# A change to a kernel

A Trainium2 kernel in Tile. Each change is traced through the code before it is run; then its result is given, and at the end why.

## The inputs

From the reference program:

~~~python
D_MODEL = 1024
BATCH = 1
SEQ = 512
DEPTH = 2
N_A = DEPTH // 2
N_B = DEPTH - N_A
CONV_WIDTH = 31
N_HEADS = 8
HEAD_DIM = 64
V_DIM = 2 * HEAD_DIM
QK_WIDTH = 2 * N_HEADS * HEAD_DIM
V_WIDTH = N_HEADS * V_DIM
N_BUCKETS = 32
MAX_DISTANCE = 128
Q_BLOCK = 128
N_EXPERTS = 16
N_GROUPS = 4
EXPERTS_PER_GROUP = N_EXPERTS // N_GROUPS
TOP_K = 2
D_EXPERT = 512
ALPHA = (2.0 * DEPTH) ** 0.25
BETA = (8.0 * DEPTH) ** -0.25
LN_EPS = 1e-5
kernel_name = "yoco_conformer_diffattn_grouped_moe"
_drawn_inputs = setup_inputs
def setup_inputs(seed: int = 0) -> dict:
    key = jax.random.key(seed)
    ks = jax.random.split(key, 32)
    nrm = jax.random.normal
    D, f32 = D_MODEL, jnp.float32
    w_kv_k = nrm(ks[9], (D, QK_WIDTH), f32) * D ** -0.5
    w_kv_v = nrm(ks[10], (D, V_WIDTH), f32) * D ** -0.5 * BETA
    return {
        "x": nrm(ks[0], (BATCH, SEQ, D), f32),
        "a_w_pw1": nrm(ks[1], (N_A, D, 2 * D), f32) * D ** -0.5,
        "a_b_pw1": 0.02 * nrm(ks[2], (N_A, 2 * D), f32),
        "a_w_dw": nrm(ks[3], (N_A, CONV_WIDTH, D), f32) * CONV_WIDTH ** -0.5,
        "a_b_dw": 0.02 * nrm(ks[4], (N_A, D), f32),
        "a_ln_g": 1.0 + 0.02 * nrm(ks[5], (N_A, D), f32),
        "a_ln_b": 0.02 * nrm(ks[6], (N_A, D), f32),
        "a_w_pw2": nrm(ks[7], (N_A, D, D), f32) * D ** -0.5 * BETA,
        "a_b_pw2": 0.02 * nrm(ks[8], (N_A, D), f32),
        "w_kv": jnp.concatenate([w_kv_k, w_kv_v], axis=1),
        "b_w_q": nrm(ks[11], (N_B, D, QK_WIDTH), f32) * D ** -0.5,
        "b_lambda": 0.1 * nrm(ks[12], (N_B, 4, HEAD_DIM), f32),
        "b_subln_g": 1.0 + 0.02 * nrm(ks[13], (N_B, V_DIM), f32),
        "b_w_o": nrm(ks[14], (N_B, V_WIDTH, D), f32) * V_WIDTH ** -0.5 * BETA,
        "rel_bias": 0.5 * nrm(ks[15], (N_BUCKETS, N_HEADS), f32),
        "ln_mix_g": 1.0 + 0.02 * nrm(ks[16], (DEPTH, D), f32),
        "ln_mix_b": 0.02 * nrm(ks[17], (DEPTH, D), f32),
        "ln_ffn_g": 1.0 + 0.02 * nrm(ks[18], (DEPTH, D), f32),
        "ln_ffn_b": 0.02 * nrm(ks[19], (DEPTH, D), f32),
        "router_w": nrm(ks[20], (D, N_EXPERTS), f32) * D ** -0.5,
        "router_bias": 0.01 * nrm(ks[21], (N_EXPERTS,), f32),
        "moe_w_gate": nrm(ks[22], (DEPTH, N_EXPERTS, D, D_EXPERT), f32) * D ** -0.5,
        "moe_w_up": nrm(ks[23], (DEPTH, N_EXPERTS, D, D_EXPERT), f32) * D ** -0.5,
        "moe_w_down": nrm(ks[24], (DEPTH, N_EXPERTS, D_EXPERT, D), f32) * D_EXPERT ** -0.5 * BETA,
    }
def setup_inputs(seed=0):
    import zlib
    import numpy as np
    out = dict(_drawn_inputs(seed))
    spreads = {}
    factors = {'a_b_pw1': 3.638, 'b_subln_g': 4.482}
    for name, (base, spread) in spreads.items():
        noise = np.random.default_rng([zlib.crc32(name.encode()), seed]).standard_normal(out[name].shape)
        drawn = base * np.exp(spread * noise) if base else spread * noise
        out[name] = __import__('jax').numpy.asarray(drawn.astype(out[name].dtype))
    for name, factor in factors.items():
        out[name] = (out[name] * factor).astype(out[name].dtype)
    return out
~~~

## The kernel

This version passes the check below. Parts that the changes do not touch are left out, as marked.

~~~python
import math
from contextlib import ExitStack
import numpy as np
import concourse.bass as bass
import concourse.tile as tile
from concourse import mybir
from concourse._compat import with_exitstack
F32 = mybir.dt.float32
F32R = mybir.dt.float32r
F16 = mybir.dt.float16
I32 = mybir.dt.int32
AF = mybir.ActivationFunctionType
ALU = mybir.AluOpType
AX = mybir.AxisListType
PSUM = bass.MemoryType.PSUM
DRAM = bass.MemoryType.DRAM
P = 128
D = 1024
T = 512
NT = T // P
KC = D // P
TAPS = 31
HEADS = 8
E = 16
NG = 4
F = 512
EPS = 1e-5
ALPHA = 4.0 ** 0.25
LAM0 = 0.8 - 0.6 * math.exp(-0.3 * 1)
BIG = 1.0e30
MAX_EXTRA = 7
RAW = 4
PE_CHUNKS = (5, 6, 7)
C_ID, C_TRI, C_IOTA, C_TID, C_REV, C_EXP, C_T16 = 0, 128, 256, 384, 388, 404, 420
C_W = 676
L_REL = 384
def shape_constants():
# ... lines 38 to 52 left out
    oh = np.zeros((33, L_REL), np.float32)
# ... lines 54 to 61 left out
def trunk(ctx: ExitStack, tc, x, a_w_pw1, a_b_pw1, a_w_dw, a_b_dw, a_ln_g, a_ln_b, a_w_pw2, a_b_pw2,
# ... lines 63 to 66 left out
    V, A, G, S, PE = nc.vector, nc.scalar, nc.gpsimd, nc.sync, nc.tensor
    uid = [0]
    def nm(s):
        uid[0] += 1
        return f"{s}_{uid[0]}"
    cp = ctx.enter_context(tc.tile_pool(name="cp", bufs=1))
# ... lines 73 to 75 left out
    def psum_plan(**tags):
        pst.close()
        p = pst.enter_context(tc.tile_pool(name=nm("ps"), bufs=1, space=PSUM, reuse_waits="tile"))
# ... lines 79 to 81 left out
    dr = ctx.enter_context(tc.tile_pool(name="dr", bufs=1, space=DRAM))
    def pbank(tag, shape):
        p, n = psum[tag]
        return p.tile(shape, F32, tag=tag, name=nm(tag), bufs=n)
    def bank(shape):
        return pbank("mm", shape)
    def tbank(shape):
        return pbank("tp", shape)
    psum_plan(mm=6, tp=2)
    def piece(src, shape):
        raw = ring.tile(shape, F32, tag="raw", name=nm("raw"), bufs=RAW)
        S.dma_start(raw, src)
        hi = ring.tile(shape, F32R, tag="hi", name=nm("hi"))
        lo = ring.tile(shape, F32R, tag="lo", name=nm("lo"))
        A.activation(hi, raw, AF.Copy)
        V.tensor_tensor(lo, raw, hi.bitcast(F32), op=ALU.subtract)
        return hi, lo
    def split(hi, lo, src):
        A.activation(hi, src, AF.Copy)
        V.tensor_tensor(lo, src, hi.bitcast(F32), op=ALU.subtract)
    def dense_pieces(w, c0):
        v = w[:, c0:c0 + 512].rearrange("(h j p) c -> h p j c", h=2, p=P)
        return [piece(v[h], [P, 4, 512]) for h in range(2)]
    def mm3(acc, sh, sl, mh, ml, first, last):
        PE.matmul(acc, sh, mh, start=first, stop=False)
# ... lines 107 to 113 stand in the diff
    cs = cp.tile([P, C_W - P], F32, name="cs")
    G.dma_start(cs, cst[:, P:C_W])
    tid = cs[:, C_TID - P:C_TID - P + NT]
    rev = cs[:, C_REV - P:C_REV - P + E]
    eidx = cs[:, C_EXP - P:C_EXP - P + E]
    mhalf = cp.tile([P, 8], F32, name="mhalf")
    V.memset(mhalf, -0.5)
    ones = cp.tile([P, P], F32, name="ones")
    V.memset(ones, 1.0)
    ones16 = cp.tile([P, P], F16, name="ones16")
    V.memset(ones16, 1.0)
    tri16 = cp.tile([P, P], F16, name="tri16")
# ... lines 126 to 131 stand in the diff
        t = cp.tile([P, 8], F32, tag="rs_t", name=nm("rs_t"), bufs=4)
        if scale is None:
            V.tensor_scalar(t[:, :n], var, EPS, None, op0=ALU.add)
        else:
            V.tensor_scalar(t[:, :n], var, scale, EPS, op0=ALU.mult, op1=ALU.add)
        G.tensor_tensor(dst, t[:, :n], mhalf[:, :n], op=ALU.pow)
    def layer_norm(r, g_bc, b_bc):
        st = cp.tile([P, 2, 6], F32, tag="ln_st", name=nm("ln_st"), bufs=4)
        for h in range(2):
            V.bn_stats(st[:, h], r[:, h * 512:(h + 1) * 512])
        mv = cp.tile([P, 2], F32, tag="ln_mv", name=nm("ln_mv"), bufs=4)
# ... lines 143 to 150 stand in the diff
        return t
    def transpose_tokens(dsts, src, strided):
        v = src.rearrange("t (p j) -> t j p", j=KC) if strided else src.rearrange("t (j p) -> t j p", p=P)
        for h in range(2):
            pt = tbank([P, 4, P])
            for j in range(4):
                PE.transpose(pt[:, j], v[:, 4 * h + j], ident)
# ... lines 158 to 173 stand in the diff
        sel = t4("sel", [P, NT, E])
        V.tensor_tensor(sel, aff, rb[:, None, :].to_broadcast([P, NT, E]), op=ALU.add)
        s5 = sel.rearrange("p t (g a b) -> p (t g) a b", g=NG, a=2)
        mx = t4("gmx", [P, NT * NG, 2])
        mn = t4("gmn", [P, NT * NG, 2])
        V.tensor_tensor(mx, s5[:, :, :, 0], s5[:, :, :, 1], op=ALU.max)
        V.tensor_tensor(mn, s5[:, :, :, 0], s5[:, :, :, 1], op=ALU.min)
# ... lines 181 to 213 stand in the diff
        PE.matmul(pc[:, 0:NT], tri16, msk, start=True, stop=False)
# ... lines 215 to 240 stand in the diff
        for k in (2, 3):
            V.tensor_scalar(nb2, cnt, float(k * P), None, op0=ALU.is_gt)
            V.tensor_tensor(nb, nb, nb2, op=ALU.add)
        nx = t4("nx", [P, 1])
# ... lines 245 to 270 stand in the diff
                                     in_offset=bass.IndirectOffsetOnAxis(ap=ixcol, axis=0),
                                     bounds_check=T - 1, oob_is_err=False)
                return xg
            def transposed(xg):
                xh = mp.tile([P, KC, P], F32R, tag="xgh", name=nm("xgh"))
                xl = mp.tile([P, KC, P], F32R, tag="xgl", name=nm("xgl"))
                transpose_tokens(lambda h, pt: split(xh[:, 4 * h:4 * h + 4], xl[:, 4 * h:4 * h + 4], pt), xg, True)
                return xh, xl
# ... lines 279 to 281 left out
            def halves_out(w):
                v = w.rearrange("(p j) d -> p j d", j=4)
                return [piece(v[:, 2 * h:2 * h + 2], [P, 2, D]) for h in range(2)]
            def project(xh, xl, w):
                acc = bank([P, F])
                for h in range(2):
                    wh, wl = w[h]
                    for j in range(4):
# ... lines 290 to 296 stand in the diff
                A.activation(sg, g, AF.Silu)
                u = project(xh, xl, halves_in(wu))
                hh = mp.tile([P, F], F32, tag="hh", name=nm("hh"))
                V.tensor_tensor(hh, sg, u, op=ALU.mult)
                hT = mp.tile([P, 4, P], F32R, tag="hTh", name=nm("hTh"))
                hL = mp.tile([P, 4, P], F32R, tag="hTl", name=nm("hTl"))
                hv = hh.rearrange("t (p j) -> t j p", j=4)
                pt = tbank([P, 4, P])
                for j in range(4):
                    PE.transpose(pt[:, j], hv[:, j], ident)
                split(hT, hL, pt)
                wdp = halves_out(wd)
                y = mp.tile([P, D], F32, tag="y", name=nm("y"))
                accs = [bank([P, 512]) for _ in range(2)]
                for h in range(2):
                    wh, wl = wdp[h]
                    for n in range(2):
                        c = slice(n * 512, (n + 1) * 512)
                        for j in range(2):
# ... lines 316 to 410 stand in the diff
        xt = [m0.tile([P, D], F32, name=f"xt{b}") for b in range(NT)]
        for b in range(NT):
            S.dma_start(xt[b], x[0, P * b:P * (b + 1)])
        xh = m0.tile([P, KC, T], F32R, tag="Ah", name="xh")
        xl = m0.tile([P, KC, T], F32R, tag="Al", name="xl")
        y = m0.tile([P, KC, T], F32, name="yconv")
# ... lines 417 to 423 stand in the diff
                transpose_tokens(lambda h, pt: split(xh[:, 4 * h:4 * h + 4, tsl], xl[:, 4 * h:4 * h + 4, tsl], pt),
                                 xt[b], False)
            h = ma.tile([P, KC, T + TAPS - 1], F32, name="hglu")
            G.memset(h[:, :, 0:TAPS - 1], 0.0)
            for half in range(2):
                wa = dense_pieces(w1, 512 * half)
                if half == 0:
                    vr = ring.tile([41, P], F32, tag="raw", name="vr", bufs=RAW)
                    A.dma_start(vr[0:16], a_b_pw1[0].rearrange("(c p) -> c p", p=P))
                    A.dma_start(vr[16:24], a_b_dw[0].rearrange("(c p) -> c p", p=P))
                    A.dma_start(vr[24:32], a_ln_g[0].rearrange("(c p) -> c p", p=P))
                    A.dma_start(vr[32:40], a_ln_b[0].rearrange("(c p) -> c p", p=P))
                    A.dma_start(vr[40:41], b_subln_g)
                    wr = ring.tile([TAPS, D], F32, tag="raw", name="wr", bufs=RAW)
                    A.dma_start(wr, a_w_dw[0])
# ... lines 439 to 441 left out
                    for q in range(2):
                        pt = tbank([P, 4, 32])
# ... lines 444 to 447 left out
                accs = []
                for cc in range(4):
                    acc = bank([P, T])
                    for k in range(KC):
                        wh, wl = wa[k // 4]
# ... lines 453 to 455 left out
                wg = dense_pieces(w1, D + 512 * half)
                for cc in range(4):
                    c = 4 * half + cc
                    acc = bank([P, T])
                    for k in range(KC):
                        wh, wl = wg[k // 4]
                        sl = slice(cc * P, (cc + 1) * P)
                        mm3(acc, wh[:, k % 4, sl], wl[:, k % 4, sl], xh[:, k], xl[:, k], k == 0, k == KC - 1)
                    sg = ma.tile([P, T], F32, tag="sig", name=nm("sig"), bufs=1)
# ... lines 465 to 474 left out
            for c in PE_CHUNKS:
# ... lines 476 to 478 left out
                acc = bank([P, T])
# ... lines 480 to 499 left out
        with tc.tile_pool(name="m0b", bufs=1, reuse_waits="tile") as mb:
            w2p = [dense_pieces(w2, 512 * n) for n in range(2)]
            g0 = vec_bc(mb, ln_mix_g[0], "g0")
            b0 = vec_bc(mb, ln_mix_b[0], "b0")
            st = cp.tile([P, NT, 2, 6], F32, name="cst6")
            for hf in range(2):
                for b in range(NT):
                    pt = tbank([P, 4, P])
                    for j in range(4):
                        PE.transpose(pt[:, j], y[:, 4 * hf + j, P * b:P * (b + 1)], ident)
                    V.bn_stats(st[:, b, hf], pt)
            mv = cp.tile([P, NT, 2], F32, name="cmv")
            for b in range(NT):
                V.bn_aggr(mv[:, b], st[:, b])
            rs = cp.tile([P, NT], F32, name="crs")
# ... lines 515 to 550 stand in the diff
            rh = mb.tile([33, L_REL], F32, name="rh")
            A.dma_start(rh, relhot)
            for h in range(HEADS):
                rbc = mb.tile([33, P], F32, tag="rbc", name=nm("rbc"), bufs=2)
                V.tensor_scalar(rbc, ones[0:33], rel[:, h:h + 1], None, op0=ALU.mult)
                pb = tbank([P, L_REL])
                PE.matmul(pb, rbc, rh, start=True, stop=True)
                bb = mb.tile([P, L_REL], F32, tag="bb", name=nm("bb"), bufs=2)
                V.tensor_copy(bb, pb)
                S.dma_start(brel[h], bb)
            lam4 = mb.tile([P, 4, 64], F32, name="lam4")
            A.dma_start(lam4, b_lambda[0][None, :, :].to_broadcast([P, 4, 64]))
            lj = mb.tile([P, 64], F32, name="lj")
            l2 = cp.tile([P, 2], F32, name="l2")
            for i in range(2):
                V.tensor_tensor_reduce(lj, lam4[:, 2 * i], lam4[:, 2 * i + 1], 1.0, 0.0, op0=ALU.mult, op1=ALU.add,
                                       accum_out=l2[:, i:i + 1])
            A.activation(l2, l2, AF.Exp)
            nlam = cp.tile([P, 1], F32, name="nlam")
            V.tensor_tensor(nlam, l2[:, 1:2], l2[:, 0:1], op=ALU.subtract)
            V.tensor_scalar(nlam, nlam, -LAM0, None, op0=ALU.add)
# ... lines 572 to 594 stand in the diff
                tsl = slice(P * b, P * (b + 1))
                acc = bank([P, 512])
                for k in range(KC):
# ... lines 598 to 610 stand in the diff
                for cc in range(4):
                    acc = bank([P, T])
                    sl = slice(cc * P, (cc + 1) * P)
                    for k in range(KC):
                        wh, wl = wa[k // 4]
# ... lines 616 to 621 stand in the diff
        wo = [dense_pieces(b_w_o[0], 512 * n) for n in range(2)]
        lg = cp.tile([P, NT, E], F32, tag="lg", name=nm("lg"))
        psum_plan(sc=2, po=1, tp=2, mm=1)
        row = {}
        def scores(i, h):
            tsl = slice(P * i, P * (i + 1))
            nk = P * (i + 1)
            nbias = min(nk, 2 * P)
            bp = 64 * (h % 2)
            if h == 0:
                row[i] = dict(ob=at.tile([P, HEADS, P], F32, tag="ob", name=nm("ob"), bufs=2),
                              ss=cp.tile([P, HEADS], F32, tag="ss", name=nm("ss"), bufs=2))
            sc = pbank("sc", [P, 2, T])
# ... lines 635 to 654 left out
        def turn(i, h):
            u = row[i, h]
            pt = tbank([P, 4, P])
# ... lines 658 to 681 left out
        def close_row(i):
            tsl = slice(P * i, P * (i + 1))
            xr = at.tile([P, D], F32, tag="xr1", name=nm("xr1"), bufs=1)
# ... lines 685 to 687 left out
            def osplit(h, pt):
                d = slice(4 * h, 4 * h + 4)
                A.activation(oh_[:, d], pt, AF.Copy, scale=sub[:, 0:1])
                V.scalar_tensor_tensor(ol_[:, d], pt, sub[:, 0:1], oh_[:, d].bitcast(F32),
                                       op0=ALU.mult, op1=ALU.subtract)
            transpose_tokens(osplit, row[i]["ob"].rearrange("t h d -> t (h d)"), False)
            yield
            for n in range(2):
                acc = bank([P, 512])
                for k in range(KC):
                    wh, wl = wo[n][k // 4]
                    mm3(acc, oh_[:, k], ol_[:, k], wh[:, k % 4], wl[:, k % 4], k == 0, k == KC - 1)
                c = slice(512 * n, 512 * (n + 1))
                V.scalar_tensor_tensor(xr[:, c], xr[:, c], ALPHA, acc, op0=ALU.mult, op1=ALU.add)
                yield
            layer_norm(xr, g1, b1)
# ... lines 704 to 709 stand in the diff
            if n < len(units):
                scores(*units[n])
            if 0 <= n - 1 < len(units):
                turn(*units[n - 1])
            if n >= 2:
                values(*units[n - 2])
                if todo and next(todo[0], True):
                    todo.pop(0)
                if units[n - 2][1] == HEADS - 1:
                    todo.append(close_row(units[n - 2][0]))
        for gen in todo:
            for _ in gen:
# ... lines 722 to 734 stand in the diff
        "ln_mix_g", "ln_mix_b", "ln_ffn_g", "ln_ffn_b",
        "router_w", "router_bias", "moe_w_gate", "moe_w_up", "moe_w_down"]
def kernel(**inputs):
    import concourse.bacc as bacc
    from concourse.bass_utils import run_bass_kernel_spmd
    nc = bacc.Bacc("TRN2", target_bir_lowering=False, num_devices=1)
    arrays, args = {}, []
    cst, relhot = shape_constants()
    for name in _INS + ["cst", "relhot"]:
        a = np.ascontiguousarray({"cst": cst, "relhot": relhot}[name] if name in ("cst", "relhot") else inputs[name])
        arrays[f"in_{name}"] = a
        args.append(nc.dram_tensor(f"in_{name}", a.shape, mybir.dt.from_np(a.dtype), kind="ExternalInput").ap())
    args.append(nc.dram_tensor("out", (1, T, D), F32, kind="ExternalOutput").ap())
# ... lines 748 to 751 left out
~~~

## The check

Each version is built for the chip and then run in the instruction-level simulator with its race detector on. The run must end, and the outputs must be finite and agree with the reference within bounds. A version can fail by a data race, a semaphore race, a deadlock, NaN or inf, wrong values, a read of memory that it has not written, or a refusal by the build. The simulator fills memory that was never written with NaN and refuses most reads of bytes that still belong to an earlier tile. Tile gives a tile its slot at its first write; tiles of one tag take their slots in the order in which the code first writes them, while other ready work may be reordered; a deadlock over slots is found when the kernel is built.

## Change 1, to the kernel above

~~~diff
--- before.py
+++ after.py
@@ -107,7 +107,7 @@
         PE.matmul(acc, sh, ml, start=False, stop=False)
         PE.matmul(acc, sl, mh, start=False, stop=last)
     xs = [dr.tile([T, D], F32, name=f"xs{i}") for i in range(3)]
-    ys = [dr.tile([2 * T, D], F32, name=f"ys{i}") for i in range(2)]
+    ys = [dr.tile([T, D], F32, name=f"ys{i}") for i in range(2)]
     brel = dr.tile([HEADS, P, L_REL], F32, name="brel")
     ident = cp.tile([P, P], F32, name="ident")
     A.dma_start(ident, cst[:, C_ID:C_ID + P])
@@ -126,6 +126,8 @@
     V.tensor_copy(tri16, cs[:, C_TRI - P:C_TRI - P + P])
     iota1 = cp.tile([P, P], F16, name="iota1")
     V.tensor_copy(iota1, cs[:, C_IOTA - P:C_IOTA - P + P])
+    tidp = cp.tile([P, NT], F16, name="tidp")
+    V.tensor_scalar(tidp, tid, 1.0, None, op0=ALU.add)
     rw = cp.tile([P, KC, E], F32, name="rw")
     rb = cp.tile([P, E], F32, name="rb")
     def rstd_of(dst, var, n, scale=None):
@@ -143,8 +145,12 @@
         V.bn_aggr(mv, st)
         rs = cp.tile([P, 1], F32, tag="ln_rs", name=nm("ln_rs"), bufs=4)
         rstd_of(rs, mv[:, 1:2], 1)
-        V.scalar_tensor_tensor(r, r, mv[:, 0:1], g_bc, op0=ALU.subtract, op1=ALU.mult)
-        V.scalar_tensor_tensor(r, r, rs[:, 0:1], b_bc, op0=ALU.mult, op1=ALU.add)
+        for h in range(2):
+            c = slice(h * 512, (h + 1) * 512)
+            V.scalar_tensor_tensor(r[:, c], r[:, c], mv[:, 0:1], g_bc[:, c], op0=ALU.subtract, op1=ALU.mult)
+        for h in range(2):
+            c = slice(h * 512, (h + 1) * 512)
+            V.scalar_tensor_tensor(r[:, c], r[:, c], rs[:, 0:1], b_bc[:, c], op0=ALU.mult, op1=ALU.add)
     def vec_bc(pool, src, name):
         t = pool.tile([P, D], F32, name=nm(name), tag=name)
         S.dma_start(t, src[None, :].to_broadcast([P, D]))
@@ -158,16 +164,14 @@
             dsts(h, pt)
     def router_logits(lg, tb, xt, pool, bufs=2):
         rxT = pool.tile([P, KC, P], F32, tag="rxT", name=nm("rxT"), bufs=bufs)
-        transpose_tokens(lambda h, pt: A.activation(rxT[:, 4 * h:4 * h + 4], pt, AF.Copy), xt, True)
+        transpose_tokens(lambda h, pt: A.activation(rxT[:, 4 * h:4 * h + 4], pt, AF.Copy), xt, False)
         pl = tbank([P, E])
         for j in range(KC):
             PE.matmul(pl, rxT[:, j], rw[:, j], start=(j == 0), stop=(j == KC - 1))
         V.tensor_copy(lg[:, tb], pl)
+    def t4(name, shape, dt=F32):
+        return cp.tile(shape, dt, tag=name, name=nm(name))
     def route(lg):
-        def t4(name, shape, dt=F32):
-            return cp.tile(shape, dt, tag=name, name=nm(name))
-        def bc(ap):
-            return ap.to_broadcast([P, NT, E])
         rev_b = rev[:, None, :].to_broadcast([P, NT, E])
         aff = t4("aff", [P, NT, E])
         A.activation(aff, lg, AF.Sigmoid)
@@ -181,33 +185,28 @@
         q1 = t4("gq1", [P, NT * NG])
         q2 = t4("gq2", [P, NT * NG])
         q3 = t4("gq3", [P, NT * NG])
-        V.tensor_tensor(q1, mx[:, :, 0], mx[:, :, 1], op=ALU.max)
         V.tensor_tensor(q2, mx[:, :, 0], mx[:, :, 1], op=ALU.min)
         V.tensor_tensor(q3, mn[:, :, 0], mn[:, :, 1], op=ALU.max)
+        V.tensor_tensor(q1, mx[:, :, 0], mx[:, :, 1], op=ALU.max)
         V.tensor_tensor(q2, q2, q3, op=ALU.max)
         V.tensor_tensor(q1, q1, q2, op=ALU.add)
         q1v = q1.rearrange("p (t g) -> p t g", g=NG)
         m1 = t4("gm1", [P, NT, 1])
-        def first_hot(dst, key, revb, n):
+        def first_hot(dst, key, revb, n, op):
             V.tensor_reduce(m1, key, axis=AX.X, op=ALU.max)
             V.tensor_tensor(dst, key, m1.to_broadcast([P, NT, n]), op=ALU.is_equal)
             V.tensor_tensor(dst, dst, revb, op=ALU.mult)
             V.tensor_reduce(m1, dst, axis=AX.X, op=ALU.max)
-            V.tensor_tensor(dst, dst, m1.to_broadcast([P, NT, n]), op=ALU.is_equal)
-        gh = t4("gh", [P, NT, NG])
-        first_hot(gh, q1v, rev[:, None, 0:NG].to_broadcast([P, NT, NG]), NG)
-        pen = t4("gpen", [P, NT, NG])
-        V.tensor_scalar(pen, gh, -1.0, BIG, op0=ALU.add, op1=ALU.mult)
+            V.tensor_tensor(dst, dst, m1.to_broadcast([P, NT, n]), op=op)
+        gn = t4("gn", [P, NT, NG])
+        first_hot(gn, q1v, rev[:, None, 0:NG].to_broadcast([P, NT, NG]), NG, ALU.not_equal)
         s4 = sel.rearrange("p t (g e) -> p t g e", g=NG)
-        gh_b = gh[:, :, :, None].to_broadcast([P, NT, NG, 4])
-        pen_b = pen[:, :, :, None].to_broadcast([P, NT, NG, 4])
-        V.tensor_tensor(s4, s4, gh_b, op=ALU.mult)
-        V.tensor_tensor(s4, s4, pen_b, op=ALU.add)
+        V.scalar_tensor_tensor(s4, gn[:, :, :, None].to_broadcast([P, NT, NG, 4]), -BIG, s4, op0=ALU.mult, op1=ALU.add)
         o1 = t4("o1", [P, NT, E])
         o2 = t4("o2", [P, NT, E])
-        first_hot(o1, sel, rev_b, E)
+        first_hot(o1, sel, rev_b, E, ALU.is_equal)
         V.scalar_tensor_tensor(sel, o1, -4.0 * BIG, sel, op0=ALU.mult, op1=ALU.add)
-        first_hot(o2, sel, rev_b, E)
+        first_hot(o2, sel, rev_b, E, ALU.is_equal)
         msk = t4("msk", [P, NT, E], F16)
         V.tensor_tensor(msk, o1, o2, op=ALU.add)
         pc = bank([P, NT + 1, E])
@@ -215,26 +214,26 @@
         for b in range(NT - 1):
             PE.matmul(pc[:, b + 1:NT], ones16, msk[:, b:b + 1].to_broadcast([P, NT - 1 - b, E]),
                       start=False, stop=(b == NT - 2))
+        pos = t4("pos", [P, NT, E])
+        V.scalar_tensor_tensor(pos, pc[:, 0:NT], 1.0, msk, op0=ALU.add, op1=ALU.mult)
         for b in range(NT):
             PE.matmul(pc[:, NT], ones16, msk[:, b], start=(b == 0), stop=(b == NT - 1))
-        pos = t4("pos", [P, NT, E])
-        V.scalar_tensor_tensor(pos, pc[:, 0:NT], 1.0, msk, op0=ALU.add, op1=ALU.mult)
+        return dict(pos=pos, msk=msk, aff=aff, pc=pc, m1=m1, gt=o1)
+    def route_gates(R):
+        g, m1 = R["gt"], R["m1"]
+        V.tensor_tensor(g, R["aff"], R["msk"], op=ALU.mult)
+        V.tensor_reduce(m1, g, axis=AX.X, op=ALU.add)
+        V.reciprocal(m1, m1)
+        V.tensor_tensor(g, g, m1.to_broadcast([P, NT, E]), op=ALU.mult)
+        gp = t4("gp", [P, NT, E, 3], F16)
+        V.tensor_copy(gp[:, :, :, 0], g)
+        for k in (1, 2):
+            V.tensor_tensor(g, g, gp[:, :, :, k - 1], op=ALU.subtract)
+            V.tensor_scalar(g, g, 4096.0, None, op0=ALU.mult)
+            V.tensor_copy(gp[:, :, :, k], g)
+        R["gp"] = gp
         cnt = t4("cnt", [P, E])
-        V.tensor_copy(cnt, pc[:, NT])
-        pl = t4("pl", [P, NT, E, 2], F16)
-        tid_b = tid[:, :, None].to_broadcast([P, NT, E])
-        V.tensor_scalar(pl[:, :, :, 0], tid_b, 1.0, None, op0=ALU.add)
-        t2 = t4("t2", [P, NT, E])
-        V.tensor_scalar(t2, tid_b, 2.0, 1.0, op0=ALU.mult, op1=ALU.add)
-        V.tensor_tensor(pl[:, :, :, 1], t2, o2, op=ALU.add)
-        gates = t4("gates", [P, NT, 2])
-        V.tensor_tensor(o1, o1, aff, op=ALU.mult)
-        V.tensor_reduce(gates[:, :, 0:1], o1, axis=AX.X, op=ALU.add)
-        V.tensor_tensor(aff, o2, aff, op=ALU.mult)
-        V.tensor_reduce(gates[:, :, 1:2], aff, axis=AX.X, op=ALU.add)
-        V.tensor_tensor(m1, gates[:, :, 0:1], gates[:, :, 1:2], op=ALU.add)
-        V.reciprocal(m1, m1)
-        V.tensor_tensor(gates, gates, m1.to_broadcast([P, NT, 2]), op=ALU.mult)
+        V.tensor_copy(cnt, R["pc"][:, NT])
         nb = t4("nb", [P, E])
         nb2 = t4("nb2", [P, E])
         V.tensor_scalar(nb, cnt, float(P), None, op0=ALU.is_gt)
@@ -245,26 +244,31 @@
         V.tensor_reduce(nx, nb, axis=AX.X, op=ALU.add)
         nxi = t4("nxi", [P, 1], I32)
         V.tensor_copy(nxi, nx)
-        return dict(pos=pos, pl=pl, o2=o2, gates=gates, nb=nb, nxi=nxi, t2=t2)
+        R["nb"], R["nxi"] = nb, nxi
     def moe(l, R, xsrc, ydst):
         with ExitStack() as st:
             mp = st.enter_context(tc.tile_pool(name=f"moe{l}", bufs=2, reuse_waits="tile"))
-            xg_bufs = []
-            for i in range(3):
-                t = mp.tile([P, D], F32, name=nm("xg"), tag=f"xg{i}", bufs=1)
+            xg_bufs = [mp.tile([P, D], F32, name=f"xg{i}_{l}", tag=f"xg{i}", bufs=1) for i in range(3)]
+            for t in xg_bufs:
                 G.memset(t, 0.0)
-                xg_bufs.append(t)
-            def index_tile(ips, n):
-                pad = mp.tile([P, 4, 2], F32, tag="pad", name=nm("pad"))
-                V.tensor_scalar(pad[:, :n], ips, 0.0, 4096.0, op0=ALU.is_equal, op1=ALU.mult)
-                ix = mp.tile([P, 4, 2], I32, tag="ix", name=nm("ix"), bufs=4)
-                V.scalar_tensor_tensor(ix[:, :n], ips, -1.0, pad[:, :n], op0=ALU.add, op1=ALU.add)
-                return ix
             def onehot(pcol):
                 oh = mp.tile([P, NT, P], F16, tag="oh", name=nm("oh"), bufs=3)
                 V.tensor_tensor(oh, iota1[:, None, :].to_broadcast([P, NT, P]),
                                 pcol.to_broadcast([P, NT, P]), op=ALU.is_equal)
                 return oh
+            def slot_rows(ips, n):
+                pad = mp.tile([P, 4], F32, tag="pad", name=nm("pad"))
+                V.tensor_scalar(pad[:, :n], ips, 0.0, 4096.0, op0=ALU.is_equal, op1=ALU.mult)
+                ix = mp.tile([P, 4], I32, tag="ix", name=nm("ix"), bufs=4)
+                V.scalar_tensor_tensor(ix[:, :n], ips, -1.0, pad[:, :n], op0=ALU.add, op1=ALU.add)
+                return ix
+            def slot_gates(gps, n):
+                sg = mp.tile([P, 4], F32, tag="sgate", name=nm("sgate"), bufs=4)
+                t = mp.tile([P, 4], F32, tag="sgt", name=nm("sgt"))
+                V.tensor_scalar(t[:, :n], gps[:, :, 2], 2.0 ** -24, None, op0=ALU.mult)
+                V.scalar_tensor_tensor(t[:, :n], gps[:, :, 1], 2.0 ** -12, t[:, :n], op0=ALU.mult, op1=ALU.add)
+                V.tensor_tensor(sg[:, :n], t[:, :n], gps[:, :, 0], op=ALU.add)
+                return sg
             def gather(ixcol, i):
                 xg = xg_bufs[i % 3]
                 G.indirect_dma_start(out=xg, out_offset=None, in_=xsrc[:, :],
@@ -290,7 +294,7 @@
                         k = 4 * h + j
                         mm3(acc, xh[:, k], xl[:, k], wh[:, j], wl[:, j], k == 0, k == KC - 1)
                 return acc
-            def expert(wg, wu, wd, xT, ixcol):
+            def expert(wg, wu, wd, xT, ixcol, gcol):
                 xh, xl = xT
                 g = project(xh, xl, halves_in(wg))
                 sg = mp.tile([P, F], F32, tag="sg", name=nm("sg"))
@@ -316,95 +320,118 @@
                             k = 2 * h + j
                             mm3(accs[n], hT[:, k], hL[:, k], wh[:, j, c], wl[:, j, c], k == 0, k == 3)
                 for n in range(2):
-                    A.activation(y[:, n * 512:(n + 1) * 512], accs[n], AF.Copy)
+                    A.activation(y[:, n * 512:(n + 1) * 512], accs[n], AF.Copy, scale=gcol)
                 G.indirect_dma_start(out=ydst[:, :], out_offset=bass.IndirectOffsetOnAxis(ap=ixcol, axis=0),
-                                     in_=y, in_offset=None, bounds_check=2 * T - 1, oob_is_err=False)
+                                     in_=y, in_offset=None, bounds_check=T - 1, oob_is_err=False,
+                                     compute_op=ALU.add)
+            rows, gate = {}, {}
+            def find_rows(es, ohs):
+                ips = tbank([P, len(es)])
+                for k, e in enumerate(es):
+                    ohs[e] = onehot(R["pos"][:, :, e:e + 1])
+                    for b in range(NT):
+                        PE.matmul(ips[:, k:k + 1], ohs[e][:, b], tidp[:, b:b + 1], start=(b == 0), stop=(b == NT - 1))
+                t = slot_rows(ips, len(es))
+                for k, e in enumerate(es):
+                    rows[e] = t[:, k:k + 1]
+            def find_gates(es, ohs):
+                gps = tbank([P, len(es), 3])
+                for k, e in enumerate(es):
+                    for b in range(NT):
+                        PE.matmul(gps[:, k], ohs[e][:, b], R["gp"][:, b, e], start=(b == 0), stop=(b == NT - 1))
+                t = slot_gates(gps, len(es))
+                for k, e in enumerate(es):
+                    gate[e] = t[:, k:k + 1]
+            xT, ohs = {}, {}
+            find_rows([0], ohs)
+            xT[0] = transposed(gather(rows[0], 0))
+            find_rows([1], ohs)
+            nxt = gather(rows[1], 1)
+            route_gates(R)
             n_ovf = nc.values_load(R["nxi"][0:1, 0:1], min_val=0, max_val=MAX_EXTRA)
-            ix = {}
-            def prepare(g4):
-                ips = tbank([P, 4, 2])
-                for k in range(4):
-                    e = 4 * g4 + k
-                    oh = onehot(R["pos"][:, :, e:e + 1])
-                    for b in range(NT):
-                        PE.matmul(ips[:, k], oh[:, b], R["pl"][:, b, e], start=(b == 0), stop=(b == NT - 1))
-                t = index_tile(ips, 4)
-                for k in range(4):
-                    ix[4 * g4 + k] = t[:, k]
-            xg, xT = {}, {}
-            prepare(0)
-            xg[0] = gather(ix[0][:, 0:1], 0)
-            xg[1] = gather(ix[1][:, 0:1], 1)
-            xT[0] = transposed(xg[0])
+            find_gates([0, 1], ohs)
+            def extra_block(j):
+                def t(name, shape, dt=F32):
+                    return mp.tile(shape, dt, tag=name, name=nm(name), bufs=1)
+                nb = R["nb"]
+                pre3 = t("pre3", [P, E, E])
+                V.tensor_tensor(pre3, cs[:, C_T16 - P:C_T16 - P + E * E].rearrange("p (a b) -> p a b", a=E),
+                                nb[:, None, :].to_broadcast([P, E, E]), op=ALU.mult)
+                pre = t("pre", [P, E])
+                V.tensor_reduce(pre, pre3, axis=AX.X, op=ALU.add)
+                pin = t("pin", [P, E])
+                V.tensor_tensor(pin, pre, nb, op=ALU.add)
+                s1 = t("ovs1", [P, E])
+                V.tensor_scalar(s1, pre, float(j), None, op0=ALU.is_le)
+                hot = t("ovhot", [P, E])
+                V.scalar_tensor_tensor(hot, pin, float(j), s1, op0=ALU.is_gt, op1=ALU.mult)
+                ev = t("ovev", [P, 1])
+                V.tensor_tensor(s1, hot, eidx, op=ALU.mult)
+                V.tensor_reduce(ev, s1, axis=AX.X, op=ALU.add)
+                ei = t("ovei", [P, 1], I32)
+                V.tensor_copy(ei, ev)
+                er = nc.values_load(ei[0:1, 0:1], engines=(mybir.EngineType.SP,), min_val=0, max_val=E - 1)
+                V.tensor_scalar(s1, pre, -float(P), float(P * (j + 1)), op0=ALU.mult, op1=ALU.add)
+                V.tensor_tensor(s1, s1, hot, op=ALU.mult)
+                off = t("ovoff", [P, 1])
+                V.tensor_reduce(off, s1, axis=AX.X, op=ALU.add)
+                hot_b = hot[:, None, :].to_broadcast([P, NT, E])
+                w3 = t("ovw3", [P, NT, E])
+                pj = t("ovpj", [P, NT, 1])
+                V.tensor_tensor(w3, R["pos"], hot_b, op=ALU.mult)
+                V.tensor_reduce(pj, w3, axis=AX.X, op=ALU.add)
+                V.tensor_scalar(pj, pj, off[:, 0:1], None, op0=ALU.subtract)
+                gj = t("ovgj", [P, NT, 3], F16)
+                gj32 = t("ovgj32", [P, NT, 3])
+                for k in range(3):
+                    V.tensor_tensor(w3, R["gp"][:, :, :, k], hot_b, op=ALU.mult)
+                    V.tensor_reduce(gj32[:, :, k:k + 1], w3, axis=AX.X, op=ALU.add)
+                V.tensor_copy(gj, gj32)
+                oh = onehot(pj)
+                ips = tbank([P, 1])
+                gps = tbank([P, 1, 3])
+                for b in range(NT):
+                    PE.matmul(ips, oh[:, b], tidp[:, b:b + 1], start=(b == 0), stop=(b == NT - 1))
+                for b in range(NT):
+                    PE.matmul(gps[:, 0], oh[:, b], gj[:, b], start=(b == 0), stop=(b == NT - 1))
+                ix = slot_rows(ips, 1)
+                sg = slot_gates(gps, 1)
+                xg = gather(ix[:, 0:1], E + j)
+                return dict(er=er, ix=ix, sg=sg, xT=transposed(xg))
+            def run_extra(j, blk):
+                with tc.If(n_ovf > j):
+                    if blk is None:
+                        blk = extra_block(j)
+                    def dyn(w):
+                        return w[l, bass.ds(blk["er"], 1)].rearrange("o a b -> (o a) b")
+                    expert(dyn(moe_w_gate), dyn(moe_w_up), dyn(moe_w_down), blk["xT"],
+                           blk["ix"][:, 0:1], blk["sg"][:, 0:1])
+                    if j + 1 < MAX_EXTRA:
+                        run_extra(j + 1, None)
+            groups = {0: [2, 3], 1: [4, 5, 6, 7], 5: [8, 9, 10, 11], 9: [12, 13, 14, 15]}
+            first = None
             for e in range(E):
-                if e % 4 == 0 and e // 4 + 1 < 4:
-                    prepare(e // 4 + 1)
+                if e in groups:
+                    find_rows(groups[e], ohs)
+                    find_gates(groups[e], ohs)
+                cur = nxt
                 if e + 2 < E:
-                    xg[e + 2] = gather(ix[e + 2][:, 0:1], e + 2)
-                expert(moe_w_gate[l, e], moe_w_up[l, e], moe_w_down[l, e], xT[e], ix[e][:, 1:2])
+                    nxt = gather(rows[e + 2], e + 2)
+                expert(moe_w_gate[l, e], moe_w_up[l, e], moe_w_down[l, e], xT[e], rows[e], gate[e])
                 if e + 1 < E:
-                    xT[e + 1] = transposed(xg[e + 1])
-            def extra(j):
-                with tc.If(n_ovf > j):
-                    def t(name, shape, dt=F32):
-                        return mp.tile(shape, dt, tag=name, name=nm(name), bufs=1)
-                    nb = R["nb"]
-                    pre3 = t("pre3", [P, E, E])
-                    V.tensor_tensor(pre3, cs[:, C_T16 - P:C_T16 - P + E * E].rearrange("p (a b) -> p a b", a=E),
-                                    nb[:, None, :].to_broadcast([P, E, E]), op=ALU.mult)
-                    pre = t("pre", [P, E])
-                    V.tensor_reduce(pre, pre3, axis=AX.X, op=ALU.add)
-                    pin = t("pin", [P, E])
-                    V.tensor_tensor(pin, pre, nb, op=ALU.add)
-                    s1 = t("ovs1", [P, E])
-                    V.tensor_scalar(s1, pre, float(j), None, op0=ALU.is_le)
-                    hot = t("ovhot", [P, E])
-                    V.scalar_tensor_tensor(hot, pin, float(j), s1, op0=ALU.is_gt, op1=ALU.mult)
-                    ev = t("ovev", [P, 1])
-                    V.tensor_tensor(s1, hot, eidx, op=ALU.mult)
-                    V.tensor_reduce(ev, s1, axis=AX.X, op=ALU.add)
-                    ei = t("ovei", [P, 1], I32)
-                    V.tensor_copy(ei, ev)
-                    er = nc.values_load(ei[0:1, 0:1], engines=(mybir.EngineType.SP,), min_val=0, max_val=E - 1)
-                    V.tensor_scalar(s1, pre, -float(P), float(P * (j + 1)), op0=ALU.mult, op1=ALU.add)
-                    V.tensor_tensor(s1, s1, hot, op=ALU.mult)
-                    off = t("ovoff", [P, 1])
-                    V.tensor_reduce(off, s1, axis=AX.X, op=ALU.add)
-                    hot_b = hot[:, None, :].to_broadcast([P, NT, E])
-                    w3 = t("ovw3", [P, NT, E])
-                    pj = t("ovpj", [P, NT, 1])
-                    V.tensor_tensor(w3, R["pos"], hot_b, op=ALU.mult)
-                    V.tensor_reduce(pj, w3, axis=AX.X, op=ALU.add)
-                    V.tensor_scalar(pj, pj, off[:, 0:1], None, op0=ALU.subtract)
-                    plj = t("ovplj", [P, NT, 2], F16)
-                    V.tensor_tensor(w3, R["o2"], hot_b, op=ALU.mult)
-                    kk = t("ovkk", [P, NT, 1])
-                    V.tensor_reduce(kk, w3, axis=AX.X, op=ALU.add)
-                    V.tensor_scalar(plj[:, :, 0], tid, 1.0, None, op0=ALU.add)
-                    V.tensor_tensor(plj[:, :, 1:2], kk, R["t2"][:, :, 0:1], op=ALU.add)
-                    oh = onehot(pj)
-                    ips = tbank([P, 1, 2])
-                    for b in range(NT):
-                        PE.matmul(ips[:, 0], oh[:, b], plj[:, b], start=(b == 0), stop=(b == NT - 1))
-                    ixj = index_tile(ips, 1)
-                    xgj = gather(ixj[:, 0, 0:1], E + j)
-                    def dyn(w):
-                        return w[l, bass.ds(er, 1)].rearrange("o a b -> (o a) b")
-                    expert(dyn(moe_w_gate), dyn(moe_w_up), dyn(moe_w_down), transposed(xgj), ixj[:, 0, 1:2])
-                    if j + 1 < MAX_EXTRA:
-                        extra(j + 1)
-            extra(0)
-    def combine(pool, R, xsrc, ysrc, tb, g_bc, b_bc):
-        yt = pool.tile([P, 2, D], F32, tag="yt", name=nm("yt"), bufs=2)
-        S.dma_start(yt, ysrc[2 * P * tb:2 * P * (tb + 1)].rearrange("(p k) d -> p k d", k=2))
-        xr = pool.tile([P, D], F32, tag="xr", name=nm("xr"), bufs=2)
-        S.dma_start(xr, xsrc[P * tb:P * (tb + 1)])
-        r = pool.tile([P, D], F32, tag="cr", name=nm("cr"), bufs=2)
-        A.activation(r, xr, AF.Copy, scale=ALPHA)
-        for k in range(2):
-            V.scalar_tensor_tensor(r, yt[:, k], R["gates"][:, tb, k:k + 1], r, op0=ALU.mult, op1=ALU.add)
+                    xT[e + 1] = transposed(cur)
+                if e == E - 2:
+                    first = extra_block(0)
+            run_extra(0, first)
+    def combine(pool, ysrc, tb, g_bc, b_bc):
+        r = pool.tile([P, D], F32, tag="cr", name=nm("cr"), bufs=4)
+        S.dma_start(r, ysrc[P * tb:P * (tb + 1)])
         layer_norm(r, g_bc, b_bc)
         return r
+    def out_norm(l, st):
+        p = st.enter_context(tc.tile_pool(name=f"on{l}", bufs=1, side="right", reuse_waits="tile"))
+        return vec_bc(p, ln_ffn_g[l], f"gf{l}"), vec_bc(p, ln_ffn_b[l], f"bf{l}")
+    sb0, sb1 = ExitStack(), ExitStack()
     w1 = a_w_pw1[0]
     w2 = a_w_pw2[0]
     with tc.tile_pool(name="m0", bufs=1) as m0:
@@ -417,7 +444,7 @@
         vt = cp.tile([P, 41], F32, name="vt")
         with tc.tile_pool(name="m0a", bufs=1) as ma:
             wT = ma.tile([P, KC, 32], F32, name="wT")
-            A.dma_start(rw, router_w.rearrange("(p j) e -> p j e", j=KC))
+            A.dma_start(rw, router_w.rearrange("(j p) e -> p j e", p=P))
             A.dma_start(rb, router_bias[None, :].to_broadcast([P, E]))
             for b in range(NT):
                 tsl = slice(P * b, P * (b + 1))
@@ -515,36 +542,41 @@
             rstd_of(rs, mv[:, :, 1], NT)
             pm = bank([P, T])
             pr = bank([P, T])
-            for b in range(NT):
-                tsl = slice(P * b, P * (b + 1))
-                dm = mb.tile([P, P], F32, tag="dm", name=nm("dm"), bufs=2)
-                V.tensor_scalar(dm, ident, mv[:, b, 0:1], None, op0=ALU.mult)
-                PE.matmul(pm[:, tsl], ones, dm, start=True, stop=True)
-                d2 = mb.tile([P, P], F32, tag="d2", name=nm("d2"), bufs=2)
-                V.tensor_scalar(d2, ident, rs[:, b:b + 1], None, op0=ALU.mult)
-                PE.matmul(pr[:, tsl], ones, d2, start=True, stop=True)
+            for dst, col in ((pm, mv[:, :, 0:1]), (pr, rs[:, :, None])):
+                dm = mb.tile([P, NT, P], F32, tag="dm", name=nm("dm"), bufs=1)
+                V.tensor_tensor(dm, ident[:, None, :].to_broadcast([P, NT, P]), col.to_broadcast([P, NT, P]), op=ALU.mult)
+                PE.matmul(dst, ones, dm.rearrange("p a b -> p (a b)"), start=True, stop=True)
             sh = m0.tile([P, KC, T], F32R, tag="Ah", name="sh")
             sl_ = m0.tile([P, KC, T], F32R, tag="Al", name="sl")
             lg = cp.tile([P, NT, E], F32, tag="lg", name=nm("lg"))
+            def pw2(acc, b, n, k):
+                wh, wl = w2p[n][k // 4]
+                tsl = slice(P * b, P * (b + 1))
+                mm3(acc, sh[:, k, tsl], sl_[:, k, tsl], wh[:, k % 4], wl[:, k % 4], k == 0, k == KC - 1)
+            early = {(b, n): bank([P, 512]) for b in range(2) for n in range(2)}
+            for c in range(KC):
+                V.tensor_tensor(y[:, c], y[:, c], pm, op=ALU.subtract)
+                V.tensor_tensor(y[:, c], y[:, c], pr, op=ALU.mult)
+                A.activation(y[:, c], y[:, c], AF.Silu, scale=vt[:, 24 + c:25 + c], bias=vt[:, 32 + c:33 + c])
+                split(sh[:, c], sl_[:, c], y[:, c])
+                for b, n in early:
+                    pw2(early[b, n], b, n, c)
             for b in range(NT):
                 tsl = slice(P * b, P * (b + 1))
-                yv = y[:, :, tsl]
-                V.tensor_tensor(yv, yv, pm[:, None, tsl].to_broadcast([P, KC, P]), op=ALU.subtract)
-                V.tensor_tensor(yv, yv, pr[:, None, tsl].to_broadcast([P, KC, P]), op=ALU.mult)
-                for c in range(KC):
-                    A.activation(y[:, c, tsl], y[:, c, tsl], AF.Silu, scale=vt[:, 24 + c:25 + c],
-                                 bias=vt[:, 32 + c:33 + c])
-                split(sh[:, :, tsl], sl_[:, :, tsl], yv)
                 for n in range(2):
-                    acc = bank([P, 512])
-                    for k in range(KC):
-                        wh, wl = w2p[n][k // 4]
-                        mm3(acc, sh[:, k, tsl], sl_[:, k, tsl], wh[:, k % 4], wl[:, k % 4], k == 0, k == KC - 1)
+                    if b < 2:
+                        acc = early[b, n]
+                    else:
+                        acc = bank([P, 512])
+                        for k in range(KC):
+                            pw2(acc, b, n, k)
                     c = slice(512 * n, 512 * (n + 1))
                     V.tensor_tensor(xt[b][:, c], xt[b][:, c], acc, op=ALU.add)
                 layer_norm(xt[b], g0, b0)
                 S.dma_start(xs[0][tsl], xt[b])
-                router_logits(lg, b, xt[b], mb)
+                router_logits(lg, b, xt[b], mb, 1)
+                A.activation(xt[b], xt[b], AF.Copy, scale=ALPHA)
+                S.dma_start(ys[0][tsl], xt[b])
             rel = mb.tile([33, HEADS], F32, name="rel")
             V.memset(rel, 1.0)
             A.dma_start(rel[0:32], rel_bias)
@@ -572,23 +604,29 @@
             sub = cp.tile([P, 1], F32, name="sub")
             V.tensor_scalar(sub, vt[:, 40:41], 1.0 - LAM0, None, op0=ALU.mult)
             R = route(lg)
+    gf, bf = out_norm(0, sb0)
     moe(0, R, xs[0], ys[0])
     with ExitStack() as st:
         xst = ExitStack()
+        vp = st.enter_context(tc.tile_pool(name="m1v", bufs=1, reuse_waits="tile"))
+        vv = vp.tile([P, NT, D], F32, name="vv")
         xp = xst.enter_context(tc.tile_pool(name="m1x", bufs=1, side="right", reuse_waits="tile"))
-        vp = st.enter_context(tc.tile_pool(name="m1v", bufs=1, reuse_waits="tile"))
         xh = xp.tile([P, KC, T], F32R, name="xh1")
         xl = xp.tile([P, KC, T], F32R, name="xl1")
-        vv = vp.tile([P, NT, D], F32, name="vv")
         with tc.tile_pool(name="cmb0", bufs=1, reuse_waits="tile") as cb:
-            gf = vec_bc(cb, ln_ffn_g[0], "gf0")
-            bf = vec_bc(cb, ln_ffn_b[0], "bf0")
             for b in range(NT):
                 tsl = slice(P * b, P * (b + 1))
-                r = combine(cb, R, xs[0], ys[0], b, gf, bf)
+                r = combine(cb, ys[0], b, gf, bf)
                 S.dma_start(xs[1][tsl], r)
                 transpose_tokens(lambda h, pt: split(xh[:, 4 * h:4 * h + 4, tsl], xl[:, 4 * h:4 * h + 4, tsl], pt),
                                  r, False)
+        kq = st.enter_context(tc.tile_pool(name="m1kq", bufs=1, reuse_waits="tile"))
+        kT = kq.tile([P, KC, T], F32, name="kT")
+        qT = kq.tile([P, KC, T], F32, name="qT")
+        bias = kq.tile([P, HEADS, 2 * P], F32, name="bias")
+        br = brel[:, :, :]
+        S.dma_start(bias, bass.AP(tensor=br.tensor, offset=br.offset + P - 1,
+                                  ap=[[L_REL - 1, P], [L_REL * P, HEADS], [1, 2 * P]]))
         for n in range(2):
             wv = dense_pieces(w_kv, D + 512 * n)
             for b in range(NT):
@@ -598,13 +636,6 @@
                     wh, wl = wv[k // 4]
                     mm3(acc, xh[:, k, tsl], xl[:, k, tsl], wh[:, k % 4], wl[:, k % 4], k == 0, k == KC - 1)
                 A.activation(vv[:, b, 512 * n:512 * (n + 1)], acc, AF.Copy)
-        kq = st.enter_context(tc.tile_pool(name="m1kq", bufs=1, reuse_waits="tile"))
-        kT = kq.tile([P, KC, T], F32, name="kT")
-        qT = kq.tile([P, KC, T], F32, name="qT")
-        bias = kq.tile([P, HEADS, 2 * P], F32, name="bias")
-        br = brel[:, :, :]
-        S.dma_start(bias, bass.AP(tensor=br.tensor, offset=br.offset + P - 1,
-                                  ap=[[L_REL - 1, P], [L_REL * P, HEADS], [1, 2 * P]]))
         for dst, w, sc in ((kT, w_kv, 1.0), (qT, b_w_q[0], 0.125)):
             for half in range(2):
                 wa = dense_pieces(w, 512 * half)
@@ -616,6 +647,7 @@
                         mm3(acc, wh[:, k % 4, sl], wl[:, k % 4, sl], xh[:, k], xl[:, k], k == 0, k == KC - 1)
                     A.activation(dst[:, 4 * half + cc], acc, AF.Copy, scale=sc)
         xst.close()
+        sb0.close()
         at = st.enter_context(tc.tile_pool(name="m1a", bufs=1, reuse_waits="tile"))
         g1 = vec_bc(at, ln_mix_g[1], "g1")
         b1 = vec_bc(at, ln_mix_b[1], "b1")
@@ -704,6 +736,8 @@
             S.dma_start(xs[2][tsl], xr)
             yield
             router_logits(lg, i, xr, at, 1)
+            A.activation(xr, xr, AF.Copy, scale=ALPHA)
+            S.dma_start(ys[1][tsl], xr)
         units = [(i, h) for i in reversed(range(NT)) for h in range(HEADS)]
         todo = []
         for n in range(len(units) + 2):
@@ -722,13 +756,13 @@
                 pass
         psum_plan(mm=6, tp=2)
         R = route(lg)
+    gf, bf = out_norm(1, sb1)
     moe(1, R, xs[2], ys[1])
     with tc.tile_pool(name="cmb1", bufs=1, reuse_waits="tile") as cb:
-        gf = vec_bc(cb, ln_ffn_g[1], "gf1")
-        bf = vec_bc(cb, ln_ffn_b[1], "bf1")
         for b in range(NT):
-            r = combine(cb, R, xs[2], ys[1], b, gf, bf)
+            r = combine(cb, ys[1], b, gf, bf)
             S.dma_start(out[0, P * b:P * (b + 1)], r)
+    sb1.close()
     pst.close()
 _INS = ["x", "a_w_pw1", "a_b_pw1", "a_w_dw", "a_b_dw", "a_ln_g", "a_ln_b", "a_w_pw2", "a_b_pw2",
         "w_kv", "b_w_q", "b_lambda", "b_subln_g", "b_w_o", "rel_bias",
~~~

### Trace

1. The hunks in order.
   - `ys` shrinks from 2T to T rows. `tidp` [P,4] F16 is new. `layer_norm` works in halves.
   - `router_logits` uses the unstrided transpose, and `t4` moves out. In `route`, `q1` moves, `first_hot` takes an op, and `gn` replaces `gh` and `pen`. `pos` is read earlier, and the gates move to `route_gates` with an F16 triple `gp`.
   - In `moe`: `slot_rows`, `slot_gates`, `find_rows`, `find_gates`, tags `ix`, `sgate`, `oh`, an accumulating scatter, and `extra_block(0)` outside the If.
   - `combine` reads one tile. `out_norm` opens right-side pools `sb0` and `sb1`. The `rw` layout changes.
   - The convolution norm works by channel with four early accumulators. ALPHA·x goes to `ys`. Pools `vp`, `xp`, `kq` move.

2. Router layout. `rw` is now `"(j p) e -> p j e"`, so `rw[p,j]` is row 128j+p. With strided False the transpose puts column 128j+p at `rxT[p,j]`. The two agree. Expert inputs still use strided True and their weight views are untouched.

3. `layer_norm`: both halves subtract with `mv` and `g_bc[:, c]`, then scale with `rs`. `mv` comes from the full row before any write to `r`. Same arithmetic.

4. Group choice. `first_hot(gn, ..., not_equal)`: after the mult, a non-maximal entry is 0 and m1 is the largest `rev` among the maxima. The same compare as `is_equal` chose the group before, so `gn` is its complement. `s4 = gn*(-BIG) + s4` leaves the chosen group exact and puts the others near -1e30. The first winner drops to -4e30, so the second comes from the same group. The broadcast has strides (4,1,0) and its two outer dims form one run of 16, so it spans two real dims. Whether `scalar_tensor_tensor` takes this pattern is not stated in the Trainium skill. The shape reduces to a simple one, so a small doubt stays.

5. PSUM in `route`. `pos` reads `pc[:, 0:NT]`, then the count group starts with `start=(b == 0)` in the same bank. The Trainium skill's PSUM page says a first matmul clears bits of the bank and not data, and the cumulative group is finished by then. `pc` lives until `V.tensor_copy(cnt, R["pc"][:, NT])`. Between them only `tbank` tiles are used, so no `mm` slot is wanted.

6. Gate arithmetic. `g = aff*msk`, the sum over 16 entries holds two gates, and the reciprocal normalises. `gt=o1` is overwritten only after `msk` and `sel` have read it. `gp0 = f16(g)`; the residual times 4096 gives `gp1`, and again `gp2`. `slot_gates` returns gp0 + 2^-12·gp1 + 2^-24·gp2, which matches. Each Vector instruction there has one PSUM input. Reductions write F32 (`gj32`), so no low-precision accumulation appears.

7. Row index. `tidp` = tid+1, at most 512, exact in F16. An empty slot gives 0, so 0-1+4096 = 4095 > T-1 and is skipped in both gather and scatter. Real rows in one expert differ, so no index repeats within one DMA, the case the Trainium skill's DMA page warns of. Old rows 2·tid+k were read back as 2(128·tb+p)+k, so tid is 128b+p and T rows suffice.

8. Accumulating scatter. The skill's DMA page requires an accumulate to wait for earlier access of the same bytes. Every scatter names `out=ydst[:, :]`, a Tile DRAM tile, so each pair is a tracked write-after-write. The initial bytes come from `S.dma_start(ys[0][tsl], xt[b])` for b = 0..3, and from `close_row` for `ys[1]`, i = 3..0. `xt[b]` is scaled in place after `xs` and `router_logits` read it; those are tracked reads. The issuer is `G`, the engine the page demands for accumulation. `scale=gcol` is [P,1] F32, a form `osplit` also has.

9. Slots of `oh`, `bufs=3`. Experts 0 and 1 take two; [2,3] take the third and a freed one. For [4,5,6,7] `find_rows` writes four one-hots before `find_gates` reads the first. Is it a cycle? oh7 waits for oh4's release, which needs the `gps[:, 0]` matmuls. Those need oh4, `R["gp"]` and a `tp` slot. `tp=2`: `ips` holds one, and the other was a transpose tile already read by `split`. `gps` is first written after `ips`, so tag order holds. These matmuls depend on nothing of `ips`, so they are ready work and may go ahead of expert 7's `ips` matmuls. oh4 is released, oh7 is written, and `ips` finishes. No cycle. Groups at e=5 and e=9 repeat it.

10. Slots of `ix`, `bufs=4`: tiles {0},{1},{2,3},{4..7}, then {8..11} replaces {0} at e=5, {12..15} replaces {1} at e=9, and block 0 replaces {2,3} at e=14. All replaced tiles are finished. `sgate`: {0,1},{2,3},{4..7},{8..11}; {12..15} over {0,1}; block 0 over {2,3}. Also free.

11. Gather rotation. e=0: `cur` is gather 1 and `nxt` is gather 2. e=2: `rows[4]` was made at e=1. e=6 needs `rows[8]`, made at e=5. e=10 needs `rows[12]`, made at e=9. e=13 issues gather 15; e=14 transposes it, then block 0 gathers into `xg_bufs[16 % 3]` = 1, whose occupant 13 was transposed at e=12. The `xgh` tiles then are xT14 (done), xT15 and block 0, so two slots serve.

12. Block 0 with no overflow: `nb` is 0, `hot` is 0, `er` is 0 (in range), `pj` is 0. If iota started at 0 a match would arise, but `pos` is 0 for unselected tokens in the ordinary path too, so 0 must not match. All rows are out of bounds and stale buffer data stays finite. With overflow the block's selection and offset formulas equal the old ones.

13. Nested If: block 0's `xgh`, `ix`, `sg` are written outside and read inside If 0; block 2, deeper, wants block 0's `xgh` slot. Its accessors precede If 1 in program order. How the builder places a release for a tile born outside is not printed. This is the open risk.

14. Convolution norm. `pm`, `pr` and four `early` banks make exactly `mm=6`. Bank (2,0) waits for `pm`, whose last read is at c=7 and which needs none of the later banks. Each early group has its own bank, so interleaved starts do not clear each other. `dm` is diag(ident·col) over [4,128], and ones^T·dm gives 512 columns, one bank. `y` is overwritten after the statistics transposes, tracked.

15. Pools. Right side: `sb0`, then `xp`; closed `xst`, then `sb0`. Left: `vp`, `cmb0` closed, `kq`, `at`. Both nest. `sb1` closes after its last use. `out_norm` adds 8 KiB during `moe` while `index_tile` and small tiles change little; the total cannot be formed from the printed lines. `cmb0` falls from 40 KiB to 16 KiB. The bias load from `brel` follows its writes by the DRAM tile `brel`, through the same `bass.AP` as before.

16. Weighing. No certain fault was met. The riskiest new access is the accumulating scatter into `ys`, closed by the `ALPHA` stores and by the whole-tile `out=ydst[:, :]`. The four one-hots in three slots close by the ready gate matmuls. What remains is build-side: releases across the If, and space. The forecast is a pass.

Verdict before the run: it passes the check (chance of passing: 74 in 100).

### Result

The version deadlocked.

~~~text
DeadlockException: Deadlock detected!
Tile ix_825_4732 (needed by I-4674, BassTileConditionalBlock from kernel.py::402) is waiting for a slot of tag 'ix' of pool 'moe0' (bufs=4); only 1 of that tag's slots is held (by ix_746_4385), but this control-flow block can't start until as many are free as its body uses.
If the tiles on a line above must be live at the same time, raise bufs= for their tag or give some of them another tag.
  line 782, in kernel: with tile.TileContext(nc) as tc:
~~~

## Trying a fix

The message says that the If of `moe0` needs `ix_825_4732` while `ix_746_4385` holds one of four `ix` slots. The held tile is block 0's: `first = extra_block(0)` writes it outside, and `expert` reads `blk["ix"]` inside `run_extra(0, first)`. Nested blocks 1 to 6 write six more `ix` tiles, so the body asks for all four slots. Three are free, and the fourth is still held by block 0's tile, which the waiting nested If 1 does not use. Hoisting block 0 set this off; step 10 counted replacements only, and step 13 left the If open. `sgate` (six against four) and `xgh`, `xgl` (six against two) have the same slip. A repair must keep block 0's four tiles out of tags that the body rotates. Raising `bufs` could merely raise the claim; own single-slot tags keep the hoist.

~~~diff
--- before.py
+++ after.py
@@ -257,12 +257,12 @@
                                 pcol.to_broadcast([P, NT, P]), op=ALU.is_equal)
                 return oh
-            def slot_rows(ips, n):
+            def slot_rows(ips, n, own=""):
                 pad = mp.tile([P, 4], F32, tag="pad", name=nm("pad"))
                 V.tensor_scalar(pad[:, :n], ips, 0.0, 4096.0, op0=ALU.is_equal, op1=ALU.mult)
-                ix = mp.tile([P, 4], I32, tag="ix", name=nm("ix"), bufs=4)
+                ix = mp.tile([P, 4], I32, tag="ix" + own, name=nm("ix"), bufs=1 if own else 4)
                 V.scalar_tensor_tensor(ix[:, :n], ips, -1.0, pad[:, :n], op0=ALU.add, op1=ALU.add)
                 return ix
-            def slot_gates(gps, n):
-                sg = mp.tile([P, 4], F32, tag="sgate", name=nm("sgate"), bufs=4)
+            def slot_gates(gps, n, own=""):
+                sg = mp.tile([P, 4], F32, tag="sgate" + own, name=nm("sgate"), bufs=1 if own else 4)
                 t = mp.tile([P, 4], F32, tag="sgt", name=nm("sgt"))
                 V.tensor_scalar(t[:, :n], gps[:, :, 2], 2.0 ** -24, None, op0=ALU.mult)
@@ -276,7 +276,7 @@
                                      bounds_check=T - 1, oob_is_err=False)
                 return xg
-            def transposed(xg):
-                xh = mp.tile([P, KC, P], F32R, tag="xgh", name=nm("xgh"))
-                xl = mp.tile([P, KC, P], F32R, tag="xgl", name=nm("xgl"))
+            def transposed(xg, own=""):
+                xh = mp.tile([P, KC, P], F32R, tag="xgh" + own, name=nm("xgh"), bufs=1 if own else 2)
+                xl = mp.tile([P, KC, P], F32R, tag="xgl" + own, name=nm("xgl"), bufs=1 if own else 2)
                 transpose_tokens(lambda h, pt: split(xh[:, 4 * h:4 * h + 4], xl[:, 4 * h:4 * h + 4], pt), xg, True)
                 return xh, xl
@@ -351,5 +351,5 @@
             n_ovf = nc.values_load(R["nxi"][0:1, 0:1], min_val=0, max_val=MAX_EXTRA)
             find_gates([0, 1], ohs)
-            def extra_block(j):
+            def extra_block(j, own=""):
                 def t(name, shape, dt=F32):
                     return mp.tile(shape, dt, tag=name, name=nm(name), bufs=1)
@@ -395,8 +395,8 @@
                 for b in range(NT):
                     PE.matmul(gps[:, 0], oh[:, b], gj[:, b], start=(b == 0), stop=(b == NT - 1))
-                ix = slot_rows(ips, 1)
-                sg = slot_gates(gps, 1)
+                ix = slot_rows(ips, 1, own)
+                sg = slot_gates(gps, 1, own)
                 xg = gather(ix[:, 0:1], E + j)
-                return dict(er=er, ix=ix, sg=sg, xT=transposed(xg))
+                return dict(er=er, ix=ix, sg=sg, xT=transposed(xg, own))
             def run_extra(j, blk):
                 with tc.If(n_ovf > j):
@@ -422,5 +422,5 @@
                     xT[e + 1] = transposed(cur)
                 if e == E - 2:
-                    first = extra_block(0)
+                    first = extra_block(0, "_first")
             run_extra(0, first)
     def combine(pool, ysrc, tb, g_bc, b_bc):
~~~

Every slot of `ix`, `sgate`, `xgh` and `xgl` is free before If 0, because block 0 no longer holds one. Block 0's other tiles have their last use before the If, and the nested blocks use theirs before the next If. The new tags cost about 8 KiB per partition; the printed `moe` tiles come to roughly 73 KiB with `out_norm`, below the 96 KiB of `vp`, `xp`, `kq` and `sb0` together. The accumulating scatter remains untested. Chance of passing: 82 in 100.

The patched version passed the check.

The pass confirms that tiles held across the If blocked it; the patched version was not run on a chip. The patch cures the fault for the check and keeps the hoist whole, at about 8 KiB per partition. No run tested the `ix`, `sgate`, `xgh` and `xgl` tags apart. "A repair must keep block 0's four tiles out of tags that the body rotates" is too strong: the body writes six `ix` tiles, so by count seven slots would serve, while five or six would only raise the claim if the demand is capped as inferred below.

## Why change 1 failed

The rule comes from the message: a conditional block starts only when as many slots of a tag are free as its body uses, at least where the body uses no tile written before it (the `xg` tiles, one slot each, are held and used inside the If). That the demand is capped at `bufs` is inferred, since the old `extra` wrote seven `ix` tiles under four slots. It created them all inside the If, so no slot of these tags was held across the If's start.

On a chip. The build stops while the instructions are being ordered, so no program exists and nothing reaches a chip.

The trace in hindsight. Step 13 stood at the right place and left it open: "How the builder places a release for a tile born outside is not printed." `expert(...)` inside If 0 reads `blk["ix"]`, so the slot is still held when If 0 starts; whether it is free again before the nested If 1 starts depends on where the release is placed, and the message shows that it was not. That the block waits at its start for its whole body's slots is stated only by the message. The step looked at `xgh` between nested Ifs, and did not count what the nested If 1 needs before it starts.

Step 10 ended its count of `ix` and `sgate` at block 0 and left out the tiles of the recursion. Step 11 ended "so two slots serve" for `xgh`. That is false while block 0 shares the tag with the body.

Printed code pointed to it: `MAX_EXTRA = 7` and the recursion inside `with tc.If`. Step 16 named "releases across the If" as what remained, but forecast a pass without counting the slots. The one-hot argument of step 9 stands, and the patched version keeps those lines.

To carry over. When a tile is written before a Tile If and still has a use inside it, its slot is held across the If's start, and here it was still held at the start of the nested If. For each tag with such a slot, count the held slots plus the further tiles that the Ifs nested in the body write, against `bufs`. A tag with no slot held there may have more tiles in the body than slots, as in the old `extra`.
